# A change to a kernel

A Trainium2 kernel in Tile for eight cores. Each change is traced through the code before it is run; then its result is given, and at the end why.

## The inputs

From the reference program:

~~~python
D_MODEL = 1024
BATCH = 1
SEQ = 256
DEPTH = 2
GRID_W = 64
CTX_LEN = 256
RMS_EPS = 1e-6
ROPE_BASE = 10000.0
N_MOD = 6
RET_HEADS = 4
RET_DK = 64
RET_DV = 128
RET_CHUNK = 128
CONV_WIDTH = 512
MLA_HEADS = 8
MLA_Q_RANK = 384
MLA_KV_RANK = 256
MLA_NOPE = 64
MLA_ROPE = 32
MLA_V = 64
ATTN_BLOCK = 128
N_BRANCH = 3
N_EXPERTS = 16
N_GROUPS = 4
EXPERTS_PER_GROUP = N_EXPERTS // N_GROUPS
TOP_K = 2
D_EXPERT = 512
IN_SIZES = (RET_HEADS * RET_DK, RET_HEADS * RET_DK, RET_HEADS * RET_DV, RET_HEADS * RET_DV,
            CONV_WIDTH, CONV_WIDTH, CONV_WIDTH, MLA_Q_RANK, MLA_KV_RANK, MLA_ROPE, N_BRANCH * D_MODEL)
IN_COLS = sum(IN_SIZES)
kernel_name = "hybrid_retention_conv_mla_moe_dit"
~~~

The reference program's inputs, by name, type and shape, before any split over the cores:

~~~text
x: bfloat16 [1, 256, 1024]
c: bfloat16 [1, 1024]
ctx: bfloat16 [1, 256, 1024]
c_ctx: bfloat16 [1024]
w_ada: bfloat16 [2, 1024, 6144]
b_ada: bfloat16 [2, 6144]
norm1: bfloat16 [2, 1024]
norm2: bfloat16 [2, 1024]
w_in: bfloat16 [2, 1024, 6816]
ret_decay: bfloat16 [2, 2, 4]
ret_gn: bfloat16 [2, 512]
w_ret_o: bfloat16 [2, 512, 1024]
conv_w: bfloat16 [2, 512, 3]
w_conv_o: bfloat16 [2, 512, 1024]
mla_q_norm: bfloat16 [2, 384]
w_uq: bfloat16 [2, 384, 768]
mla_kv_norm: bfloat16 [2, 256]
w_ukv: bfloat16 [2, 256, 1024]
w_mla_o: bfloat16 [2, 512, 1024]
w_out: bfloat16 [2, 1024, 1024]
w_router: bfloat16 [1024, 16]
router_bias: bfloat16 [16]
w1: bfloat16 [2, 16, 1024, 512]
w3: bfloat16 [2, 16, 1024, 512]
w2: bfloat16 [2, 16, 512, 1024]
final_norm: bfloat16 [1024]
~~~

## The kernel

This version passes the check below. Parts that the changes do not touch are left out, as marked.

~~~python
import numpy as np
import concourse.bass as bass
from concourse import mybir
F32 = mybir.dt.float32
BF = mybir.dt.bfloat16
F16 = mybir.dt.float16
OP = mybir.AluOpType
AF = mybir.ActivationFunctionType
AX = mybir.AxisListType
EPS = 1e-6
SLOTS = (128, 96)
GROUPS = [list(range(8))]
ALL = ("core_a", "core_b", "hbm")
def dump(nc, name, ap):
    pass
def input_shard_spec():
    return {
        "w_ada": (None, None, ALL),
        "b_ada": (None, ALL),
        "w1": (None, ALL, None, None),
        "w3": (None, ALL, None, None),
        "w2": (None, ALL, None, None),
    }
def _rope_pair(ang):
    c = np.concatenate([np.cos(ang), np.cos(ang)], -1)
    s = np.concatenate([-np.sin(ang), np.sin(ang)], -1)
    return c, s
# ... lines 28 to 48 left out
def kernel(tc, ins, outs):
    nc = tc.nc
    V, S, G, T = nc.vector, nc.scalar, nc.gpsimd, nc.tensor
# ... lines 52 to 65 left out
    sl_np = np.concatenate([u_np, np.ones((128, 1, 128)), np.tile(tt_, (128, 1))[:, None], d_np], axis=1)
# ... lines 67 to 74 left out
    def after(inst, prev):
        tc.add_manual_dep(inst.ins, prev.ins.name, mybir.DependencyInfo(mybir.DependencyClass.Sync, mybir.DependencyReason.DATA),
                          reason="paced load")
    paced = []
    pace = [3]
    def load(out, in_, depth=None, gate=None):
        i = nc.sync.dma_start(out=out, in_=in_)
        depth = depth or pace[0]
        if len(paced) >= depth:
            after(i, paced[-depth])
        if gate is not None:
            after(i, gate)
        paced.append(i)
        return i
    def exchange(out, in_, **pat):
        with tc.collective(replica_groups=GROUPS, shared_outs=[out], sems=1) as cc:
            (recv,) = cc.sems
            inc = cc.remote_dma_broadcast_einops(out, in_, remote_sem=recv, **pat)
            cc.wait_inc(recv, inc, acquire=[out])
    def exchange_parts(parts, **pat):
        with tc.collective(replica_groups=GROUPS, shared_outs=[o for p in parts for o, _ in p], sems=len(parts)) as cc:
            incs = [sum(cc.remote_dma_broadcast_einops(o, i, remote_sem=sem, **pat) for o, i in p) for p, sem in zip(parts, cc.sems)]
            for p, sem, inc in zip(parts, cc.sems, incs):
                cc.wait_inc(sem, inc, acquire=[o for o, _ in p])
    from contextlib import ExitStack
    with ExitStack() as es:
        es.enter_context(tc.manual_schedule(engines={mybir.EngineType.SP}))
        cpool = es.enter_context(tc.sbuf_pool(name="const", bufs=1))
        wpool = es.enter_context(tc.sbuf_pool(name="wts", bufs=1))
        moep = es.enter_context(tc.sbuf_pool(name="moe", bufs=4))
        apool = es.enter_context(tc.sbuf_pool(name="act", bufs=1))
        tp = es.enter_context(tc.sbuf_pool(name="tmp", bufs=2))
        psb = es.enter_context(tc.psum_pool(name="psb", bufs=5))
        pst = es.enter_context(tc.psum_pool(name="pst", bufs=2))
        pss = es.enter_context(tc.psum_pool(name="pss", bufs=1))
        def big():
            return psb.tile([128, 512], F32, name="big")
        def trp():
            return pst.tile([128, 1024], BF, name="trp")
        def trh():
            return pst.tile([128, 1024], F16, name="trp")
        def small():
            return pss.tile([128, 512], F32, name="small")
        vrow = cpool.tile([28, 128], BF, name="vrow")
# ... lines 119 to 121 left out
        eye = cpool.tile([128, 128], F32, name="eye")
        nc.sync.dma_start(out=eye[:], in_=id_d[:, :])
        wada = [None, None]
        def load_ada(l, gate=None, free=False):
            wada[l] = wpool.tile([128, 8, 768], BF, name="wada", tag="wada")
            src = ins["w_ada"][l].rearrange("(k p) c -> p k c", p=128)
            for q in range(4):
                load(wada[l][:, 2 * q:2 * q + 2, :], src[:, 2 * q:2 * q + 2, :], gate=gate if q == 0 else None, depth=99 if free else 3)
        xt = apool.tile([128, 4, 1024], BF, name="xt", tag="bufA")
# ... lines 131 to 133 left out
        nrow = cpool.tile([56, 128], BF, name="nrow")
# ... lines 135 to 138 left out
        W = [dict(), dict()]
        def load_in(l, gate=None):
            w = W[l]
            wi = ins["w_in"][l].rearrange("(k p) c -> p k c", p=128)
            w["lat"] = wpool.tile([128, 8, 128], BF, name="wlat", tag="wlat")
            w["kv"] = wpool.tile([128, 8, 192], BF, name="wkv", tag="wkv")
            w["qg"] = wpool.tile([128, 8, 192], BF, name="wqg", tag="wqg")
            w["conv"] = wpool.tile([128, 8, 3, 128], BF, name="wconv", tag="wconv")
            load(w["lat"][:], wi[:, :, bass.ds(pid * 128 + 3072, 128)], gate=gate)
            load(w["kv"][:, :, 0:64], wi[:, :, bass.ds(hd_ * 64 + 256, 64)])
            load(w["kv"][:, :, 64:192], wi[:, :, bass.ds(hd_ * 128 + 512, 128)])
            load(w["qg"][:, :, 0:64], wi[:, :, bass.ds(hd_ * 64, 64)])
            load(w["qg"][:, :, 64:192], wi[:, :, bass.ds(hd_ * 128 + 1024, 128)])
        def load_conv(l, bs=(2, 1, 0), gate=None):
            w = W[l]
            wi = ins["w_in"][l].rearrange("(k p) c -> p k c", p=128)
            for b in bs:
                load(w["conv"][:, :, b, :], wi[:, :, bass.ds(hd_ * 128 + (1536 + 512 * b), 128)], gate=gate)
        def load_mid(l):
            w = W[l]
            w["uq"] = wpool.tile([128, 3, 192], BF, name="wuq", tag="wuq")
            w["ukv"] = wpool.tile([128, 2, 256], BF, name="wukv", tag="wukv")
            load(w["uq"][:], ins["w_uq"][l].rearrange("(k p) c -> p k c", p=128)[:, :, bass.ds(hd_ * 192, 192)])
            load(w["ukv"][:], ins["w_ukv"][l].rearrange("(k p) c -> p k c", p=128)[:, :, bass.ds(hd_ * 256, 256)])
            w["cw"] = wpool.tile([128, 3], BF, name="cw", tag="cw", bufs=2)
            w["gn"] = wpool.tile([128, 128], BF, name="gnr", tag="gnr")
            load(w["gn"][:], ins["ret_gn"][l][bass.ds(hd_ * 128, 128)].partition_broadcast(128))
            load(w["cw"][:], ins["conv_w"][l][bass.ds(hd_ * 128, 128), :])
        def load_gate(l, gate=None):
            w = W[l]
            wi = ins["w_in"][l].rearrange("(k p) c -> p k c", p=128)
            w["gate"] = wpool.tile([128, 8, 3, 128], BF, name="wgate", tag="wgate")
            for b in range(3):
                load(w["gate"][:, :, b, :], wi[:, :, bass.ds(pid * 128 + (3744 + 1024 * b), 128)], gate=gate if b == 0 else None)
        def load_bo(l, gate=None):
            w = W[l]
            w["bo"] = wpool.tile([128, 3, 4, 128], BF, name="wbo", tag="wbo")
            for b, nm in enumerate(("w_ret_o", "w_conv_o", "w_mla_o")):
                load(w["bo"][:, b], ins[nm][l].rearrange("(k p) c -> p k c", p=128)[:, :, bass.ds(pid * 128, 128)], gate=gate if b == 0 else None)
        def load_out(l, gate=None):
            W[l]["out"] = wpool.tile([128, 8, 1024], BF, name="wout", tag="wout")
            for q in range(8):
                load(W[l]["out"][:, q], ins["w_out"][l].rearrange("(k p) c -> p k c", p=128)[:, q], gate=gate if q == 0 else None)
        def load_moe(l, gate=None):
            W[l]["w1"], W[l]["w3"] = [], []
            for e in range(2):
                for nm in ("w1", "w3"):
                    t = moep.tile([128, 8, 512], BF, name="moew", tag="moew")
                    for q in range(4):
                        load(t[:, 2 * q:2 * q + 2], ins[nm][l, e].rearrange("(k p) c -> p k c", p=128)[:, 2 * q:2 * q + 2],
                             gate=gate if q == 0 else None)
                    W[l][nm].append(t)
        def load_w2(l, gate=None):
            t = wpool.tile([128, 2, 4, 1024], BF, name="w2", tag="wout")
            for e in range(2):
                for q in range(4):
                    load(t[:, e, q], ins["w2"][l, e].rearrange("(k p) c -> p k c", p=128)[:, q], gate=gate if e + q == 0 else None)
            W[l]["w2"] = t
        rd = cpool.tile([128, 2, 2], BF, name="rd")
        nc.scalar.dma_start(out=rd[:], in_=ins["ret_decay"][:, :, bass.ds(hd_, 1)].rearrange("l d o -> l (d o)").partition_broadcast(128))
        tdt = cpool.tile([128, 4, 2, 128], F16, name="tdt")
        load(tdt[:], dt_d[bass.ds(half, 1)].rearrange("o p a t c -> (o p) a t c"))
        late = {}
        def load_rest(gate):
            load_in(0, gate=gate)
            tst = cpool.tile([128, 256], F32, name="tst")
            load(tst[:], st_d[:, :])
            thf = cpool.tile([128, 512], F32, name="thf")
            load(thf[:], hf_d[bass.ds(half, 1)].rearrange("o p c -> (o p) c"))
            load_mid(0)
            load_conv(0, bs=(2, 1))
            late.update(tst=tst, thf=thf)
        def load_rest2(gate):
# ... lines 212 to 214 left out
            wr = cpool.tile([128, 8, 16], BF, name="wr")
            load(wr[:], ins["w_router"].rearrange("(k p) e -> p k e", p=128))
            rb = cpool.tile([128, 16], BF, name="rb")
            load(rb[:], ins["router_bias"][:].partition_broadcast(128))
            xo = apool.tile([64, 1024], BF, name="xo", tag="f2b")
            load(xo[0:32, :], ins["x"][0][bass.ds(pid * 32, 32), :])
            load(xo[32:64, :], ins["ctx"][0][bass.ds(pid * 32, 32), :])
            tsl = cpool.tile([128, 6, 128], F16, name="tsl")
            load(tsl[:], sl_d[:, :, :])
            tsel = cpool.tile([16, 6, 128], F32, name="tsel")
            load(tsel[:], se_d[:, :, :])
            return wr, rb, xo, tsl, tsel
        idb = cpool.tile([128, 128], BF, name="idb")
        V.tensor_copy(idb[:], eye[:])
        idh = cpool.tile([128, 128], F16, name="idh")
        V.tensor_copy(idh[:], eye[:])
        onesb = cpool.tile([128, 128], F16, name="onesb")
        V.memset(onesb[:], 1.0)
        zero = cpool.tile([128, 128], F16, name="zero")
        V.memset(zero[:], 0.0)
        mhalf = cpool.tile([128, 1], F32, name="mhalf")
# ... lines 236 to 238 left out
        for l in range(2):
            rgs.append(cpool.tile([128, 8], F32, name=f"rgs{l}"))
            rt8.append(cpool.tile([128, 8], F32, name=f"rt8_{l}"))
            V.memset(rgs[l][:], -1e30)
            V.memset(rt8[l][:], -2e30)
        def rsqrt_of(out, in_, scale, eps, affine=True):
            p, n = out.shape[0], out.shape[1]
            if affine:
                xx = tp.tile([128, 64], F32, name="rsq_x", tag="rsq_x")[:p, :n]
                V.tensor_scalar(xx, in_, scale, eps, OP.mult, OP.add)
            else:
                xx = in_
            return G.tensor_tensor(out, xx, mhalf[:p, 0:1].to_broadcast([p, n]), OP.pow)
        def warm(n, prev, lhs=None, rhs=None):
            t = big()
            for i in range(n):
                mm = T.matmul(t[:], lhsT=idh[:] if lhs is None else lhs, rhs=tsl[:, 0:4].rearrange("p a b -> p (a b)") if rhs is None else rhs,
                              start=True, stop=True)
                if i == 0 and prev is not None:
                    after(mm, prev)
        mods = [None, None]
        DER = [dict(), dict()]
        def ada(l):
# ... lines 262 to 267 left out
            mm = cpool.tile([128, 6, 2], F32, name=f"modmine{l}")
# ... lines 269 to 271 left out
            mods[l] = cpool.tile([128, 8, 12], F32, name=f"mods{l}")
            return mm_op, lambda: exchange(mods[l][:], mm[:].rearrange("p j s -> p (j s)"), repeat="R p f -> S p R f")
        def derive(l, gate=None):
            mv = mods[l][:].rearrange("p r (j s) -> p (r j) s", s=2)
            d = DER[l]
            for nm, idx, nrm in (("s1", 1, 0), ("s4", 4, 16)):
                d[nm] = cpool.tile([128, 8, 2], F32, name=f"{nm}_{l}")
                i = V.scalar_tensor_tensor(d[nm][:], mv[:, 8 * idx:8 * idx + 8, :], 1.0,
                                       nT[:, nrm + 8 * l:nrm + 8 * l + 8].unsqueeze(2).to_broadcast([128, 8, 2]),
                                       OP.add, OP.mult)
                if gate is not None:
                    after(i, gate)
            d["m2"] = cpool.tile([128, 8, 2], F32, name=f"m2_{l}")
            i = V.tensor_scalar(d["m2"][:], mv[:, 16:24, :], 0.5, None, OP.mult)
            if gate is not None:
                after(i, gate)
            d["b0"], d["b3"], d["m5"] = mv[:, 0:8, :], mv[:, 24:32, :], mv[:, 40:48, :]
        rb5 = cpool.tile([128, 16], F32, name="rb5")
        def router_weights(l, gate=None):
            d = DER[l]
            NS = 2 - l
            d["wr"] = cpool.tile([128, 8, 2, 16], F32, name="wr2", tag="wr2")
# ... lines 294 to 296 left out
            wrf = cpool.tile([128, 8, 16], F32, name="wrf", tag="wrf")
# ... lines 298 to 305 left out
            KK = (4, 2)[l]
            bt = small()
            T.matmul(bt[0:16, 0:128], lhsT=d["b3"].rearrange("p k s -> p (k s)"), rhs=eye[:], start=True, stop=True)
            b3t = tp.tile([16, 128], F32, name="b3t", tag="b3t", bufs=1)
            S.activation(b3t[:], bt[0:16, 0:128], AF.Copy)
            d["cb"] = cpool.tile([64, 16], F32, name="cb", tag="cb")
            V.tensor_copy(d["cb"][0:32 * NS], cp[0:32 * NS, 0:16])
            return b3t
        def shift_rows(l, b3t):
            d = DER[l]
            KK = (4, 2)[l]
            bp = big()
            for kk in range(KK):
                T.matmul(bp[:, 128 * kk:128 * kk + 128], lhsT=tsel[:, 4 * l + kk, :], rhs=b3t[:], start=True, stop=True)
            d["b3row"] = cpool.tile([128, 512], F16, name="b3row", tag="b3row")
            S.activation(d["b3row"][:, 0:128 * KK], bp[:, 0:128 * KK], AF.Copy)
        hT = apool.tile([128, 8, 2, 258], F16, name="hT", tag="hT")
        G.memset(hT[:, :, :, 0:1], 0.0)
        G.memset(hT[:, :, :, 257:258], 0.0)
        junk4 = apool.tile([128, 4, 1024], BF, name="junk4", tag="bufB")
        xss = cpool.tile([128, 4], F32, name="xss")
        xrs = cpool.tile([128, 4], F32, name="xrs")
# ... lines 328 to 335 left out
        vT = cpool.tile([128, 28], F32, name="vT")
        V.tensor_copy(vT[:], vps[:, 0:28])
        nT = cpool.tile([128, 50], F32, name="nT")
        sct = cpool.tile([128, 16], F32, name="sct")
        S.activation(sct[:], vT[:, 0:16], AF.Tanh, scale=0.5)
        V.scalar_tensor_tensor(sct[:], sct[:], 1.0, vT[:, 0:16], OP.add, OP.mult)
        scb = cpool.tile([128, 2, 2, 8], F16, name="scb")
# ... lines 343 to 347 left out
        ps = big()
        for t in range(4):
            T.matmul(ps[:, 128 * t:128 * t + 128], lhsT=xrs[:, t:t + 1].to_broadcast([128, 128]), rhs=eye[:], start=True, stop=True)
        rrow = apool.tile([128, 512], F32, name="rrow", tag="f2a")
        S.activation(rrow[:], ps[:], AF.Copy)
        xs0 = wpool.tile([128, 8, 512], F32, name="xs0", tag="wout")
# ... lines 354 to 366 left out
        nab = cpool.tile([128, 4], F32, name="nab")
        rdf = cpool.tile([128, 4], F32, name="rdf")
        lg = cpool.tile([128, 4], F32, name="lg")
# ... lines 370 to 376 left out
        def decay_mask(l, gate):
            dm = cpool.tile([128, 4, 128], F16, name=f"dm{l}")
            e1 = tp.tile([128, 2, 128], F32, name="dm_b", tag="cu", bufs=1)
            e2 = tp.tile([128, 2, 128], F32, name="dm_c", tag="cy", bufs=1)
# ... lines 381 to 384 left out
            a1 = tp.tile([128, 2, 128], F32, name="dm_a", tag="pxs", bufs=1)
# ... lines 386 to 392 left out
        LO_POOL = (0, 1, 2, 4)
        hlo = apool.tile([128, 8, 2, 258], F16, name="hlo", tag="xhT")
# ... lines 395 to 409 left out
        lsc = cpool.tile([128, 2, 8], F32, name="lsc")
        lsel = cpool.tile([128, 2, 1], F32, name="lsel")
# ... lines 412 to 415 left out
        def rope(out1, src, c_t, s_t, sel, shape):
            t1 = tp.tile([128, 128], F32, name="rope_t", tag="rope_t")
            t2 = tp.tile([128, 128], F32, name="rope_u", tag="rope_u")
# ... lines 419 to 428 left out
        def sel16(v, i):
            return v.rearrange("p g (a two e) -> p g a two e", two=2, e=8)[:, :, :, i, :]
        def sel64(v, i):
            return v[:, :, 32 * i:32 * i + 32]
        for l in range(2):
            w = W[l]
            d = DER[l]
            NS = 2 if l == 0 else 1
            SL = SLOTS[l]
            TQ = NS * 128
            TT = NS * 256
            TW = NS * 32
            HP = l == 0
            hs = [hT, hlo] if HP else [hT]
            NT = len(hs)
            PE_ORDER = tc.manual_schedule(engines={mybir.EngineType.PE})
            PE_ORDER.__enter__()
            hos = [apool.tile([128, 8, 2, 130], F16, name="hown", tag=("hown", "bufB")[u]) for u in range(NT)]
            def own_half(u, kk, eng):
                eng.tensor_copy(hos[u][:, kk].rearrange("p k s t -> p (k s) t"),
                                hs[u][:, kk].rearrange("p k s t -> p (k s) t")[:, :, bass.ds(half * 128, 130)])
# ... lines 450 to 463 left out
            latm = apool.tile([128, 2, 512], F16, name="latm", tag="latm")
            VA_ORDER = tc.manual_schedule(engines={mybir.EngineType.DVE, mybir.EngineType.Activation})
            VA_ORDER.__enter__()
            lsq = tp.tile([128, 512], F16, name="lsq", tag="pe")
# ... lines 468 to 475 left out
            lss = tp.tile([128, 4], F32, name="lss", tag="lss")
# ... lines 477 to 480 left out
            lats = [apool.tile([128, 8, 2, 256], F16, name="lat", tag="bufA")]
            if HP:
# ... lines 483 to 485 left out
                lats.append(wpool.tile([128, 8, 2, 256], F16, name="latlo", tag="wada"))
# ... lines 487 to 495 left out
            lsa = tp.tile([128, 8, 4], F32, name="lsa", tag="lsa")
            kvm = apool.tile([128, 2, 192], F16, name="kvm", tag="kvm")
            kvs = apool.tile([128, 2, 2, 192], F16, name="kvs", tag="kvs")
            kva = wpool.tile([128, 8, 2, 192], F16, name="kva", tag="wout")
            pairs_v = pskv[:, 0:384].rearrange("p (s c) -> p s c", s=2)
            with tc.collective(replica_groups=GROUPS, shared_outs=[lsa[:], kva[:]] + [t[:] for t in lats], sems=3) as cc:
# ... lines 502 to 509 left out
                POOL_ORDER = tc.manual_schedule(engines={mybir.EngineType.Pool})
# ... lines 511 to 514 left out
                mrs = tp.tile([128, 6], F32, name="mrs", tag="mrs")
                mrt = tp.tile([128, 6], F32, name="mrt", tag="mrt")
# ... lines 517 to 522 left out
                cwf = cpool.tile([128, 3], F32, name="cwf", tag="cwf")
                after(G.tensor_copy(cwf[:], w["cw"][:]), lss_op)
                w["cwf"] = cwf
                rq = apool.tile([128, NS, 64], F16, name="rq", tag="rq")
                psq = big()
                def qg_part(s):
                    for k in range(8):
                        for q in range(NT):
                            T.matmul(psq[:, 192 * s:192 * s + 192], lhsT=hos[q][:, k, s, 1:129], rhs=w["qg"][:, k, :],
                                     start=(k == 0 and q == 0), stop=(k == 7 and q == NT - 1))
                sg = apool.tile([128, NS, 128], F32, name="sg", tag="sg")
                def qg_heads():
                    v = psq[:, 0:192 * NS].rearrange("p (t c) -> p t c", t=NS)
                    rope([rq[:, 0:1, :]], v[:, 0:1, 0:64], thf[:, 256:320].unsqueeze(1), thf[:, 320:384].unsqueeze(1), sel64, (1, 64))
                    if NS == 2:
                        V.tensor_copy(rq[:, 1, :], v[:, 1, 0:64])
                def sg_heads():
                    v = psq[:, 0:192 * NS].rearrange("p (t c) -> p t c", t=NS)
                    S.activation(sg[:], v[:, :, 64:192], AF.Tanh, scale=0.5)
                    V.scalar_tensor_tensor(sg[:], sg[:], 1.0, v[:, :, 64:192], OP.add, OP.mult)
                nt = 4 + NS
                kq = apool.tile([64, 6, 128], F16, name="kq", tag="kq")
                def kq_turn():
                    tps = trh()
                    for t in range(4):
                        T.transpose(tps[0:64, 128 * t:128 * t + 128], kvs[:, t % 2, t // 2, 0:64], idh[:])
                    for s in range(NS):
                        T.transpose(tps[0:64, 512 + 128 * s:640 + 128 * s], rq[:, s, :], idh[:])
                    if NS == 2:
                        S.activation(kq[:, 0:nt, :].rearrange("p t c -> p (t c)"), tps[0:64, 0:128 * nt], AF.Copy)
                    else:
                        V.tensor_copy(kq[:, 0:nt, :].rearrange("p t c -> p (t c)"), tps[0:64, 0:128 * nt])
# ... lines 555 to 558 left out
                zrc = apool.tile([128, 2, TQ], F16, name="zrc", tag="zrc")
                cps = {}
                def conv_proj(b):
                    ps = big()
                    for k in range(8):
                        for q in range(NT):
                            T.matmul(ps[:, 0:NS * 130], lhsT=w["conv"][:, k, b, :], rhs=hos[q][:, k, 0:NS, :].rearrange("p s t -> p (s t)"),
                                     start=(k == 0 and q == 0), stop=(k == 7 and q == NT - 1))
                    cps[b] = ps[:, 0:NS * 130].rearrange("p (s t) -> p s t", s=NS)
                gt = apool.tile([128, 3, TT], F16, name="gt", tag="gt")
                gps = {}
                def gate_proj(b, k0=0, k1=8):
                    if k0 == 0:
                        gps[b] = big()
                    for k in range(k0, k1):
                        T.matmul(gps[b][:, 0:TT], lhsT=w["gate"][:, k, b, :], rhs=hT[:, k, 0:NS, 1:257], start=(k == 0), stop=(k == 7))
                    if k1 == 8:
                        S.activation(gt[:, b, :], gps[b][:, 0:TT], AF.Tanh, scale=0.5)
                cu = tp.tile([128, NS, 130], F32, name="cu", tag="cu", bufs=1)
                def conv_u():
                    V.tensor_tensor(cu[:], cps[1], pxs[:], OP.mult)
                def conv_z():
                    cy = tp.tile([128, NS, 128], F32, name="cy", tag="cy", bufs=1)
                    V.tensor_scalar(cy[:], cu[:, :, 0:128], w["cwf"][:, 0:1], None, OP.mult)
                    V.scalar_tensor_tensor(cy[:], cu[:, :, 1:129], w["cwf"][:, 1:2], cy[:], OP.mult, OP.add)
                    V.scalar_tensor_tensor(cy[:], cu[:, :, 2:130], w["cwf"][:, 2:3], cy[:], OP.mult, OP.add)
                    V.tensor_tensor(zrc[:, 1, :].rearrange("p (s t) -> p s t", s=NS), cy[:], cps[0][:, :, 1:129], OP.mult)
                conv_proj(2)
                pxs = tp.tile([128, NS, 130], F32, name="pxs", tag="pxs", bufs=1)
# ... lines 588 to 594 left out
            for u in range(NT):
                qo = apool.tile([128, 3, NS, 128], F16, name="qo", tag=f"qo{u}")
# ... lines 597 to 599 left out
            if l == 0:
                pace[0] = 99
                wr, rb, xo, tsl, tsel = load_rest2(lsa_in)
            load_out(l, gate=lsa_in)
            pace[0] = 3
            G.tensor_copy(kvs[:].rearrange("p h s c -> p h (s c)"), kva[:, bass.ds(hd_ * 2, 2)].rearrange("p h s c -> p h (s c)"))
            G.tensor_tensor(sg[:], sg[:], w["gn"][:].unsqueeze(1).to_broadcast([128, NS, 128]), OP.mult)
            kv2 = [apool.tile([128, 4, 2, 3, 64], F16, name="kv2", tag=f"kv2_{u}") for u in range(NT)]
# ... lines 608 to 626 left out
            qv = ps[:, 0:192 * NS].rearrange("p (g c) -> p g c", c=96)
            sps = small()
            for t in range(4):
                for u in range(NT):
                    T.matmul(sps[:, 32 * t:32 + 32 * t], lhsT=lats[u][0:32, 5, t // 2, 128 * (t % 2):128 * (t % 2) + 128],
                             rhs=idh[0:32, 0:32], start=(u == 0), stop=(u == NT - 1))
            if l == 0:
                load_ada(1)
            load_moe(l)
# ... lines 636 to 642 left out
            def q_heads(u):
                qT = apool.tile([96, 2 * NS, 128], F16, name="qT", tag=f"qT{u}")
                tps = trh()
                for g in range(2 * NS):
                    T.transpose(tps[0:96, 128 * g:128 * g + 128], qm2[u][:, g, :], idh[:])
                V.tensor_copy(qT[:].rearrange("p g c -> p (g c)"), tps[0:96, 0:256 * NS])
                qTs.append(qT)
            q32 = tp.tile([128, 2 * NS, 96], F32, name="q32", tag="q32", bufs=1)
            qm2 = [apool.tile([128, 2 * NS, 96], F16, name="qm", tag=f"qm{u}") for u in range(NT)]
            def kv_evac(u):
                ps = kvp[u]
                for t in range(2):
                    pv = ps[:, 256 * t:256 * t + 256].rearrange("p (h b c) -> p h b c", h=2, b=2)
                    tt = 2 * u + t
                    S.activation(kv2[0][:, tt, :, 0::2, :], pv, AF.Copy, scale=mrs[:, tt:tt + 1])
                    if HP:
                        for bb in range(2):
                            V.scalar_tensor_tensor(kv2[1][:, tt, :, 2 * bb, :], pv[:, :, bb, :], mrs[:, tt:tt + 1],
                                                   kv2[0][:, tt, :, 2 * bb, :], OP.mult, OP.subtract)
            kv_evac(0)
            if HP:
                for s in range(NS):
                    S.activation(q32[:, 2 * s:2 * s + 2, :], qv[:, 2 * s:2 * s + 2, :], AF.Copy, scale=mrs[:, 4 + s:5 + s])
                rope([q32[:, :, 64:96]], q32[:, :, 64:96], *qr_t, sel16, (2 * NS, 32))
                S.activation(qm2[0][:], q32[:], AF.Copy)
                G.tensor_tensor(qm2[1][:], q32[:], qm2[0][:], OP.subtract)
                r32 = tp.tile([128, 4, 32], F32, name="r32", tag="r32")
# ... lines 670 to 685 left out
            am = apool.tile([128, 6, 128], F16, name="am", tag="am")
            def ret_scores():
                ps = big()
                for t in range(4):
                    T.matmul(ps[:, 128 * t:128 * t + 128], lhsT=kq[:, t, :], rhs=kq[:, 4, :], start=True, stop=True)
                V.tensor_tensor(am[:, 0:4, :].rearrange("p t c -> p (t c)"), ps[:],
                                dmask[l][:].rearrange("p t c -> p (t c)"), OP.mult)
                if NS == 2:
                    ps = big()
                    for t in range(2):
                        T.matmul(ps[:, 128 * t:128 * t + 128], lhsT=kq[:, 2 + t, :], rhs=kq[:, 5, :], start=True, stop=True)
                    V.tensor_tensor(am[:, 4:6, :].rearrange("p t c -> p (t c)"), ps[:, 0:256],
                                    dmask[l][:, 0:2, :].rearrange("p t c -> p (t c)"), OP.mult)
            def k_heads(u):
                kT = apool.tile([96, 2, 512], F16, name="kT", tag=("b2a", "kT1")[u])
                tps = trh()
                for h in range(2):
                    for t in range(4):
                        T.transpose(tps[0:96, 512 * h + 128 * t:512 * h + 128 * t + 128],
                                    kv2[u][:, t, h].rearrange("p a c -> p (a c)")[:, 0:96], idh[:])
                    if h == 0:
                        V.tensor_copy(kT[:, 0, :], tps[0:96, 0:512])
                    else:
                        S.activation(kT[:, 1, :], tps[0:96, 512:1024], AF.Copy)
                kTs.append(kT)
# ... lines 711 to 722 left out
            zt = apool.tile([128, NS, 128], F16, name="zt", tag="zt")
            def ret_out():
# ... lines 725 to 730 left out
                yss = tp.tile([128, 2], F32, name="yss", tag="yss")
                yrs = tp.tile([128, 2], F32, name="yrs", tag="yrs")
                for s in range(NS):
                    junk = tp.tile([128, 128], BF, name="yjunk", tag="yjunk")
# ... lines 735 to 741 left out
            PQ = [(0, 0), (0, 1), (1, 0)] if HP else [(0, 0)]
            zm = apool.tile([128, TQ], F16, name="zm", tag="zm")
            ops = small()
            om = tp.tile([128, NS, 128], F16, name="om", tag="om")
# ... lines 746 to 748 left out
            def scores(i):
# ... lines 750 to 755 left out
                mx = tp.tile([128, 4], F32, name="mx", tag="mx", bufs=4)
                V.tensor_reduce(mx[:, 1:2], ps[:, 0:nk], AX.X, OP.max, negate=True)
                pe = tp.tile([128, 512], F16, name="pe", tag="pe")
# ... lines 759 to 761 left out
            def weigh(i):
                s, h = pairs[i]
                mx, pe, nk, k0 = soft[i]
                tps = trh()
                for t in range(nk // 128):
                    T.transpose(tps[:, 128 * t:128 * t + 128], pe[:, 128 * t:128 * t + 128], idh[:])
                pT = tp.tile([128, 512], F16, name="pT", tag="pT")
                V.tensor_copy(pT[:, 0:nk], tps[:, 0:nk])
                soft[i] = (mx, pT, nk, k0)
            def values(i):
                s, h = pairs[i]
                mx, pT, nk, k0 = soft[i]
                oc = 128 * s + 64 * h
                for t in range(nk // 128):
                    for u in range(NT):
                        T.matmul(ops[:, oc:oc + 64], lhsT=pT[:, 128 * t:128 * t + 128], rhs=kv2[u][:, k0 // 128 + t, h, 2, :],
                                 start=(t == 0 and u == 0), stop=(t == nk // 128 - 1 and u == NT - 1))
                om_ops.append(V.tensor_scalar(om[:, s, 64 * h:64 * h + 64], ops[:, oc:oc + 64], mx[:, 3:4], None, OP.mult))
            def om_turn():
                tps = trh()
                for s in range(NS):
                    T.transpose(tps[:, 128 * s:128 * s + 128], om[:, s, :], idh[:])
                return V.tensor_copy(zm[:], tps[:, 0:TQ])
# ... lines 785 to 807 left out
            zrca = apool.tile([128, 8, 2, TQ], F16, name="zrca", tag="bufB")
            zma = apool.tile([128, 8, TQ], F16, name="zma", tag="bufA")
            ZX = tc.collective(replica_groups=GROUPS, shared_outs=[zrca[:], zma[:]], sems=2)
# ... lines 811 to 834 left out
            if l == 0:
                x_own = apool.tile([128, 8, 64], F32, name="x_own", tag="x_own", bufs=2)
# ... lines 837 to 843 left out
            def branch(b):
                ps = big()
                for h in range(4):
                    src = zrca[:, 2 * h:2 * h + 2, b, :] if b < 2 else zma[:, 2 * h:2 * h + 2, :]
                    mm = T.matmul(ps[:, 0:TT], lhsT=w["bo"][:, b, h, :],
                             rhs=src.rearrange("p f (s t) -> p s f t", s=NS) if NS == 2 else src,
                             start=(h == 0), stop=(h == 3))
                last_mm[0] = mm
                return ps
            macc = apool.tile([128, TT], F32, name="macc", tag="f2a")
            m1 = apool.tile([128, TT], F32, name="m1", tag="f2b")
            mb = apool.tile([128, TT], F16, name="mb", tag="mb")
# ... lines 856 to 869 left out
            mo = apool.tile([128, 8, TW], F16, name="mo", tag="mo")
# ... lines 871 to 880 left out
            def per_tok(v):
                if NS == 2:
                    return v.rearrange("p k s -> p (k s)").unsqueeze(2).to_broadcast([128, 2 * v.shape[1], 32])
                return v[:, :, 0:1].to_broadcast([128, v.shape[1], 32])
            def ks(v):
                return v.rearrange("p k (s a) -> p (k s) a", s=NS) if NS == 2 else v
            xm = apool.tile([128, 8, TW], F32, name="xm", tag="xm")
            HALVES = (slice(0, 4), slice(4, 8))
# ... lines 889 to 891 left out
            NQ = 128 // TW
            KK = 8 // NQ
            dump(nc, f"xm{l}", xm[:])
            def row_rstd(xin, groups=1, bcast=False):
                sq = tp.tile([128, 8, 64], F16, name="sq", tag="sq", bufs=1)
# ... lines 897 to 899 left out
                P = TW * groups
# ... lines 901 to 903 left out
                rs = tp.tile([128, 1], F32, name="rs", tag="rs")
# ... lines 905 to 911 left out
            PE_ORDER = tc.manual_schedule(engines={mybir.EngineType.PE})
            PE_ORDER.__enter__()
            def clear(t):
                return T.matmul(t[:, 0:4 * SL], lhsT=zero[:], rhs=tsl[:, 0:4].rearrange("p a b -> p (a b)")[:, 0:4 * SL], start=True, stop=False)
# ... lines 916 to 920 left out
            h2 = apool.tile([128, KK, NQ, TW], F16, name="h2", tag="h2")
# ... lines 922 to 931 left out
            h2k = apool.tile([128, KK, 128], F16, name="h2k", tag="qT0")
            V.scalar_tensor_tensor(h2k[:].rearrange("p k f -> p (k f)"), tps[:, 0:128 * KK], rs[:, 0:1], d["b3row"][:, 0:128 * KK], OP.mult, OP.add)
            h2a = apool.tile([128, 8, KK, 128], F16, name="h2a", tag="xhT")
            N = TW
            lg2 = tp.tile([128, 16], F32, name="lg2", tag="lg2")
            V.scalar_tensor_tensor(lg2[:N], lgt[0:N, 0:16], rs[0:N, 0:1], d["cb"][0:N], OP.mult, OP.add)
            sco = tp.tile([128, 16], F32, name="sco", tag="sco")
            bia = tp.tile([128, 16], F32, name="bia", tag="bia")
# ... lines 940 to 942 left out
            prs = tp.tile([128, 4, 6], F32, name="prs", tag="prs")
# ... lines 944 to 950 left out
            gr2 = tp.tile([128, 8], F32, name="gr2", tag="gr2")
            V.match_replace(gr2[:N], t8[:N], gs[:N], 1e30)
            pen = tp.tile([128, 4], F32, name="pen", tag="pen")
            V.tensor_scalar(pen[:N], gr2[:N, 0:4], 1e29, 10.0, OP.subtract, OP.mult)
            msk = tp.tile([128, 16], F32, name="msk", tag="msk")
            V.tensor_tensor(msk[:N].rearrange("p (g e) -> p g e", g=4), b4, pen[:N].unsqueeze(2).to_broadcast([N, 4, 4]), OP.min)
            t8b = tp.tile([128, 8], F32, name="t8b", tag="t8b")
            V.max(t8b[:N], msk[:N])
            V.memset(t8b[:N, 2:8], -2e30)
            mr = tp.tile([128, 16], F32, name="mr", tag="mr")
            V.match_replace(mr[:N], t8b[:N], msk[:N], 1e30)
            den = tp.tile([128, 2], F32, name="den", tag="den")
            V.scalar_tensor_tensor(mr[:N], mr[:N], 1e29, sco[:N], OP.is_ge, OP.mult, accum_out=den[:N, 0:1])
            V.reciprocal(den[:N, 1:2], den[:N, 0:1])
            gw = tp.tile([128, 16], F16, name="gw", tag="gw")
            gw_op = V.tensor_scalar(gw[:N], mr[:N], den[:N, 1:2], None, OP.mult)
            dump(nc, f"gw{l}", gw[:N])
            gall = tp.tile([128, 8, 16], F16, name="gall", tag="gall")
            ga = tp.tile([128, 8, 2], F16, name="ga", tag="ga")
# ... lines 970 to 980 left out
            mk = tp.tile([128, 8, 2], F16, name="mk", tag="mk")
# ... lines 982 to 988 left out
            pos = tp.tile([128, 8, 2], F32, name="pos", tag="pos")
            warm(2, V.tensor_scalar(pos[:], mk[:], -4096.0, 4096.0, OP.mult, OP.add))
            V.tensor_tensor(pos[:], pos[:], pp[:, 0:16].rearrange("p (r e) -> p r e", e=2), OP.add)
            mall = tp.tile([128, 8, 16], F16, name="mall", tag="mall")
            V.tensor_scalar(mall[0:TW], gall[0:TW], 0.0, None, OP.is_gt)
            V.tensor_copy(ga[0:TW], gall[0:TW, :, bass.ds(pid * 2, 2)])
            cnt = tp.tile([1, 1], I32, name="cnt", tag="cnt")
            def count_slots():
                for r in range(8):
                    T.matmul(pp[0:32, 64:80], lhsT=tsl[0:TW, 2, 0:32], rhs=mall[0:TW, r, :], start=(r == 0), stop=(r == 7))
                V.tensor_reduce(cnt[:], pp[0:1, 64:80], AX.X, OP.max)
            fs = apool.tile([128, 8, TT], F16, name="fs", tag="bufB")
            ENG = [mybir.EngineType.PE, mybir.EngineType.Activation, mybir.EngineType.DVE, mybir.EngineType.Pool, mybir.EngineType.SP]
            def expert_pass(base):
                if base:
                    pb_ = tp.tile([128, 8, 2], F32, name="pos_b", tag="pos_b")
                    V.tensor_scalar(pb_[:], pos[:], -float(base), None, OP.add)
                else:
                    pb_ = pos
                pg = apool.tile([128, 2, 2048], F16, name="pg", tag="bufA")
                P = pg[:, 0, :].rearrange("p (r e c) -> p r e c", r=8, e=2)
                hg = pg[:, 1, :].rearrange("p (k e c) -> p k e c", k=8, e=2)
                pk = [big() for _ in range(4)] if base else pk0
                def place(k):
                    return pk[k // 2][:, 2 * SL * (k % 2):2 * SL * (k % 2) + 2 * SL]
                if base:
                    for t in pk:
                        clear(t)
                for r in range(8):
                    for e in range(2):
                        (G if r in (2, 4, 6) and e and not base else V).tensor_scalar(P[:, r, e, 0:SL], tsl[:, 3, 0:SL], pb_[:, r, e:e + 1], None, OP.is_equal)
                    for kk in range(KK):
                        for q in range(NQ):
                            rows = slice(TW * q, TW * q + TW)
                            T.matmul(place(q * KK + kk), lhsT=h2a[rows, r, kk, :], rhs=P[rows, r, :, 0:SL], start=False,
                                     stop=(r == 7 and (q * KK + kk) % 2 == 1))
                for k in range(4):
                    src = pk[k][:, 0:4 * SL].rearrange("p (k e c) -> p k e c", e=2, k=2)
                    if k % 2 == 0:
                        S.activation(hg[:, 2 * k:2 * k + 2, :, 0:SL], src, AF.Copy)
                    else:
                        V.tensor_copy(hg[:, 2 * k:2 * k + 2, :, 0:SL], src)
                if not base:
                    count_slots()
                gp = small()
                for e2 in range(2):
                    for r in range(8):
                        T.matmul(gp[0:SL, e2:e2 + 1], lhsT=P[0:TW, r, e2, 0:SL], rhs=ga[0:TW, r, e2:e2 + 1], start=(r == 0), stop=(r == 7))
                gsl = tp.tile([128, 2], F32, name="gsl", tag="gsl")
                V.tensor_scalar(gsl[0:SL], gp[0:SL, 0:2], 0.5, None, OP.mult)
                PT = apool.tile([128, 2, TT], F16, name="PT", tag="b2b")
                tps = trh()
                for e2 in range(2):
                    for r in range(8):
                        T.transpose(tps[0:SL, TT * e2 + TW * r:TT * e2 + TW * r + TW], P[0:TW, r, e2, 0:SL], idh[0:TW, 0:TW])
                S.activation(PT[0:SL].rearrange("p e t -> p (e t)"), tps[0:SL, 0:2 * TT], AF.Copy)
                hid = apool.tile([128, 2, 4, 128], F16, name="hid", tag="b2a")
                fsl = apool.tile([128, 2, 1024], F16, name="fsl", tag="hown")
                for e in range(2):
                    pa, pb = big(), big()
                    if e == 0:
                        for t in (pa, pb):
                            clear(t)
                        for k in range(8):
                            for m in range(4):
                                for t, nm in ((pa, "w1"), (pb, "w3")):
                                    T.matmul(t[:, SL * m:SL * m + SL], lhsT=w[nm][e][:, k, 128 * m:128 * m + 128],
                                             rhs=hg[:, k, e, 0:SL], start=False, stop=(k == 7 and m == 3))
                    else:
                        for t, nm in ((pa, "w1"), (pb, "w3")):
                            for m in range(4):
                                for k in range(8):
                                    T.matmul(t[:, SL * m:SL * m + SL], lhsT=w[nm][e][:, k, 128 * m:128 * m + 128],
                                             rhs=hg[:, k, e, 0:SL], start=(k == 0), stop=(k == 7))
                    sa = tp.tile([128, 512], F16, name="sa", tag="pe")
                    S.activation(sa[:, 0:4 * SL], pa[:, 0:4 * SL], AF.Tanh, scale=0.5)
                    V.scalar_tensor_tensor(sa[:, 0:4 * SL], sa[:, 0:4 * SL], 1.0, pa[:, 0:4 * SL], OP.add, OP.mult)
                    first[0] = V.tensor_tensor(hid[:, e, :, 0:SL], sa[:, 0:4 * SL].rearrange("p (m c) -> p m c", m=4),
                                    pb[:, 0:4 * SL].rearrange("p (m c) -> p m c", m=4), OP.mult)
                for e in range(2):
                    for hh in range(2):
                        ps = big()
                        for m in range(4):
                            T.matmul(ps[0:SL, :], lhsT=hid[:, e, m, 0:SL], rhs=w["w2"][:, e, m, 512 * hh:512 * hh + 512],
                                     start=(m == 0), stop=(m == 3))
                        if hh == 0:
                            S.activation(fsl[0:SL, e, 0:512], ps[0:SL, :], AF.Copy, scale=gsl[0:SL, e:e + 1])
                        else:
                            V.tensor_scalar(fsl[0:SL, e, 512:1024], ps[0:SL, :], gsl[0:SL, e:e + 1], None, OP.mult)
                for c in range(8):
                    ps = big()
                    for e in range(2):
                        pass_mm[0] = T.matmul(ps[:, 0:TT], lhsT=fsl[0:SL, e, 128 * c:128 * c + 128], rhs=PT[0:SL, e, :], start=(e == 0), stop=(e == 1))
                    if base > SL:
                        V.tensor_tensor(fs[:, c, :], ps[:, 0:TT], fs[:, c, :], OP.add)
                    elif c % 2 == 0:
                        S.activation(fs[:, c, :], ps[:, 0:TT], AF.Copy)
                    else:
                        V.tensor_copy(fs[:, c, :], ps[:, 0:TT])
            first, pass_mm = [None], [None]
            expert_pass(0)
            PE_ORDER.__exit__(None, None, None)
            over = nc.values_load(cnt[0:1, 0:1], engines=ENG, min_val=0, max_val=512)
            pass_done, pass_end = first[0], pass_mm[0]
            if l == 0:
# ... lines 1094 to 1097 left out
                derive(1, gate=pass_done)
            def send(fr):
                exchange_parts([[(fr[:, pc], fs[:, 2 * pc:2 * pc + 2, :]) for pc in range(2 * hf, 2 * hf + 2)] for hf in range(2)],
                               rearrange="R p c (S t) -> S p R c t")
            def sum_up(fr):
                sums = [big(), big()]
                for hf in range(2):
                    for r in range(8):
                        T.matmul(sums[hf][:, 0:4 * TW].rearrange("p (a c t) -> p a c t", a=2, c=2), lhsT=idh[:], rhs=fr[:, 2 * hf:2 * hf + 2, r],
                                 start=(r == 0), stop=(r == 7))
                return sums
            def add_f(out, fr):
                sums = sum_up(fr)
                if out is not xm and l == 0:
                    warm(3, None)
                for hf in range(2):
                    kk = slice(4 * hf, 4 * hf + 4)
                    t = out[:, kk, :] if out is not xm else tp.tile([128, 4, TW], F32, name="fadd", tag="pxs", bufs=1)[:]
                    i = V.tensor_tensor(ks(t), ks(sums[hf][:, 0:4 * TW].rearrange("p (k c) -> p k c", k=4)), per_tok(d["m5"][:, kk]), OP.mult)
                    V.tensor_tensor(out[:, kk, :], t, xm[:, kk, :], OP.add)
                return i
            xnew = apool.tile([128, 8, TW], F32, name="xnew", tag="x_own", bufs=2)
            fr = apool.tile([128, 4, 8, 2, TW], F16, name="fr", tag="hT")
            send(fr)
            def more_passes(base):
                if base < TT:
                    with tc.If(over > base):
                        expert_pass(base)
                        more_passes(base + SL)
            def overflow():
                expert_pass(SL)
                more_passes(2 * SL)
                fr2 = apool.tile([128, 4, 8, 2, TW], F16, name="fr2", tag="bufA")
                send(fr2)
                add_f(xm, fr2)
            if l == 0:
                with tc.If(over > SL):
                    overflow()
                PE_ORDER = tc.manual_schedule(engines={mybir.EngineType.PE})
# ... lines 1137 to 1140 left out
                PE_END = PE_ORDER
# ... lines 1142 to 1144 left out
                xs = apool.tile([128, 8, TW], F32, name="xs", tag="f2a")
                V.tensor_tensor(ks(xs[:]), ks(xnew[:]), per_tok(d1["s1"][:]), OP.mult)
                h1 = apool.tile([128, 8, TW], F16, name="h1", tag="h2")
# ... lines 1148 to 1152 left out
                hT = apool.tile([128, 8, 2, 258], F16, name="hT", tag="hT")
# ... lines 1154 to 1159 left out
            else:
                def final(xnew):
                    PE_ORDER = tc.manual_schedule(engines={mybir.EngineType.PE})
                    PE_ORDER.__enter__()
                    warm(6, pass_mm[0])
                    add_f(xnew, fr)
                    xs = apool.tile([128, 8, TW], F16, name="xs", tag="f2a")
                    V.tensor_tensor(xs[:], xnew[:], nT[:, 32:40].unsqueeze(2).to_broadcast([128, 8, TW]), OP.mult)
                    rs = row_rstd(xnew[:])
                    tps = trh()
                    for k in range(8):
                        T.transpose(tps[0:32, 128 * k:128 * k + 128], xs[:, k, :], idh[:])
                    oo = apool.tile([32, 2, 512], BF, name="oo", tag="f2b")
                    S.activation(oo[:, 0], tps[0:32, 0:512], AF.Copy, scale=rs[0:32])
                    V.tensor_scalar(oo[:, 1], tps[0:32, 512:1024], rs[0:32], None, OP.mult)
                    oall = [apool.tile([32, 8, 512], BF, name="oall", tag="bufA"), wpool.tile([32, 8, 512], BF, name="oall", tag="wada")]
# ... lines 1176 to 1180 left out
                with tc.If(over > SL):
                    overflow()
                    final(apool.tile([128, 8, TW], F32, name="xnew", tag="x_own", bufs=2))
~~~

## The check

Each version is built for the chip and then run in the instruction-level simulator with its race detector on. The run must end, and the outputs must be finite and agree with the reference within bounds. A version can fail by a data race, a semaphore race, a deadlock, NaN or inf, wrong values, a read of memory that it has not written, or a refusal by the build. The simulator fills memory that was never written with NaN and refuses most reads of bytes that still belong to an earlier tile. Tile gives a tile its slot at its first write; tiles of one tag take their slots in the order in which the code first writes them, while other ready work may be reordered; a deadlock over slots is found when the kernel is built. The race detector takes semaphore waits and drains, with what follows from them, as order. Queue order serves between TensorE's matmuls and transposes, except in the row-tile case below; on another engine it does not order a compute instruction's write after an earlier compute instruction's read, whatever the distance. It also counts as data races, when nothing orders them, two engines on one PSUM bank and 32-partition quadrant, reads included; two matmuls from different row tiles of one tiling mode into one bank and quadrant; and two Pool instructions in which different Q7 cores both read or both write the same 16 partitions, the cores being counted from each operand's start partition. A wait on an engine's compute instruction covers its earlier compute instructions. Most reads of SBUF or PSUM bytes last written under another tensor's name are refused, padding included.

## Change 1, to the kernel above

~~~diff
--- before.py
+++ after.py
@@ -136,7 +136,7 @@
             src_ = ins[nm_] if nm_ != "final_norm" else ins[nm_][:].unsqueeze(0)
             n_ = src_.shape[0] * src_.shape[1] // 128
             load(nrow[r0_:r0_ + n_, :], src_.rearrange("l (k p) -> (l k) p", p=128))
-        W = [dict(), dict()]
+        W = [dict(w1=[], w3=[]), dict(w1=[], w3=[])]
         def load_in(l, gate=None):
             w = W[l]
             wi = ins["w_in"][l].rearrange("(k p) c -> p k c", p=128)
@@ -179,14 +179,13 @@
             W[l]["out"] = wpool.tile([128, 8, 1024], BF, name="wout", tag="wout")
             for q in range(8):
                 load(W[l]["out"][:, q], ins["w_out"][l].rearrange("(k p) c -> p k c", p=128)[:, q], gate=gate if q == 0 else None)
-        def load_moe(l, gate=None):
-            W[l]["w1"], W[l]["w3"] = [], []
-            for e in range(2):
+        def load_moe(l, es=(0, 1), gate=None):
+            for e in es:
                 for nm in ("w1", "w3"):
                     t = moep.tile([128, 8, 512], BF, name="moew", tag="moew")
                     for q in range(4):
                         load(t[:, 2 * q:2 * q + 2], ins[nm][l, e].rearrange("(k p) c -> p k c", p=128)[:, 2 * q:2 * q + 2],
-                             gate=gate if q == 0 else None)
+                             gate=gate if e + q == 0 and nm == "w1" else None)
                     W[l][nm].append(t)
         def load_w2(l, gate=None):
             t = wpool.tile([128, 2, 4, 1024], BF, name="w2", tag="wout")
@@ -632,7 +631,7 @@
                              rhs=idh[0:32, 0:32], start=(u == 0), stop=(u == NT - 1))
             if l == 0:
                 load_ada(1)
-            load_moe(l)
+            load_moe(l, (0, 1) if l == 0 else (1,))
             kr_t = tst[:, 0:128].rearrange("p (t c) -> p t c", t=4), tst[:, 128:256].rearrange("p (t c) -> p t c", t=4)
             qr_t = thf[:, 0:64 * NS].rearrange("p (g c) -> p g c", c=32), thf[:, 128:128 + 64 * NS].rearrange("p (g c) -> p g c", c=32)
             if NS == 2:
@@ -1028,20 +1027,21 @@
                         S.activation(hg[:, 2 * k:2 * k + 2, :, 0:SL], src, AF.Copy)
                     else:
                         V.tensor_copy(hg[:, 2 * k:2 * k + 2, :, 0:SL], src)
-                if not base:
-                    count_slots()
-                gp = small()
-                for e2 in range(2):
-                    for r in range(8):
-                        T.matmul(gp[0:SL, e2:e2 + 1], lhsT=P[0:TW, r, e2, 0:SL], rhs=ga[0:TW, r, e2:e2 + 1], start=(r == 0), stop=(r == 7))
+                PT = apool.tile([128, 2, TT], F16, name="PT", tag="b2b")
                 gsl = tp.tile([128, 2], F32, name="gsl", tag="gsl")
-                V.tensor_scalar(gsl[0:SL], gp[0:SL, 0:2], 0.5, None, OP.mult)
-                PT = apool.tile([128, 2, TT], F16, name="PT", tag="b2b")
-                tps = trh()
-                for e2 in range(2):
-                    for r in range(8):
-                        T.transpose(tps[0:SL, TT * e2 + TW * r:TT * e2 + TW * r + TW], P[0:TW, r, e2, 0:SL], idh[0:TW, 0:TW])
-                S.activation(PT[0:SL].rearrange("p e t -> p (e t)"), tps[0:SL, 0:2 * TT], AF.Copy)
+                def slot_views():
+                    if not base:
+                        count_slots()
+                    gp = small()
+                    for e2 in range(2):
+                        for r in range(8):
+                            T.matmul(gp[0:SL, e2:e2 + 1], lhsT=P[0:TW, r, e2, 0:SL], rhs=ga[0:TW, r, e2:e2 + 1], start=(r == 0), stop=(r == 7))
+                    V.tensor_scalar(gsl[0:SL], gp[0:SL, 0:2], 0.5, None, OP.mult)
+                    tps = trh()
+                    for e2 in range(2):
+                        for r in range(8):
+                            T.transpose(tps[0:SL, TT * e2 + TW * r:TT * e2 + TW * r + TW], P[0:TW, r, e2, 0:SL], idh[0:TW, 0:TW])
+                    S.activation(PT[0:SL].rearrange("p e t -> p (e t)"), tps[0:SL, 0:2 * TT], AF.Copy)
                 hid = apool.tile([128, 2, 4, 128], F16, name="hid", tag="b2a")
                 fsl = apool.tile([128, 2, 1024], F16, name="fsl", tag="hown")
                 for e in range(2):
@@ -1065,6 +1065,8 @@
                     V.scalar_tensor_tensor(sa[:, 0:4 * SL], sa[:, 0:4 * SL], 1.0, pa[:, 0:4 * SL], OP.add, OP.mult)
                     first[0] = V.tensor_tensor(hid[:, e, :, 0:SL], sa[:, 0:4 * SL].rearrange("p (m c) -> p m c", m=4),
                                     pb[:, 0:4 * SL].rearrange("p (m c) -> p m c", m=4), OP.mult)
+                    if e == 0:
+                        slot_views()
                 for e in range(2):
                     for hh in range(2):
                         ps = big()
@@ -1084,18 +1086,18 @@
                     elif c % 2 == 0:
                         S.activation(fs[:, c, :], ps[:, 0:TT], AF.Copy)
                     else:
-                        V.tensor_copy(fs[:, c, :], ps[:, 0:TT])
-            first, pass_mm = [None], [None]
+                        fs_op[0] = V.tensor_copy(fs[:, c, :], ps[:, 0:TT])
+            first, pass_mm, fs_op = [None], [None], [None]
             expert_pass(0)
             PE_ORDER.__exit__(None, None, None)
-            over = nc.values_load(cnt[0:1, 0:1], engines=ENG, min_val=0, max_val=512)
-            pass_done, pass_end = first[0], pass_mm[0]
+            pass_done, pass_end, fs_done = first[0], pass_mm[0], fs_op[0]
             if l == 0:
                 load_in(1)
                 load_conv(1)
                 load_mid(1)
                 load_gate(1)
                 derive(1, gate=pass_done)
+            over = nc.values_load(cnt[0:1, 0:1], engines=ENG, min_val=0, max_val=512)
             def send(fr):
                 exchange_parts([[(fr[:, pc], fs[:, 2 * pc:2 * pc + 2, :]) for pc in range(2 * hf, 2 * hf + 2)] for hf in range(2)],
                                rearrange="R p c (S t) -> S p R c t")
@@ -1133,6 +1135,9 @@
             if l == 0:
                 with tc.If(over > SL):
                     overflow()
+                pace[0] = 99
+                load_moe(1, (0,), gate=fs_done)
+                pace[0] = 3
                 PE_ORDER = tc.manual_schedule(engines={mybir.EngineType.PE})
                 PE_ORDER.__enter__()
                 warm(6, None)
~~~

### Trace

1. The diff, hunk by hunk.
 - `W` starts with empty `w1` and `w3` lists for both layers.
 - `load_moe` takes `es`, stops resetting the lists, and gates only the first w1 chunk of expert 0. It touches tag `moew`, 4 slots.
 - The mid-layer call loads both experts at l=0 and only expert 1 at l=1.
 - `count_slots`, the `gp`/`gsl` work and the `PT` transposes move into `slot_views`. This touches one `pss` bank, one `pst` bank, and tags `b2b` and `gsl`.
 - `slot_views()` runs after expert 0's `hid` write.
 - `fs_op[0]` records the odd-c vector copies.
 - `values_load` moves behind the layer-1 loads and `derive(1)`.
 - After the layer-0 `If`, `load_moe(1, (0,), gate=fs_done)` runs at pace 99.

2. List contents. Does `w[nm][e]` still index the right expert?
 - At l=0, `load_moe(0, (0, 1))` appends e0 then e1 to each list.
 - For layer 1, the call after the `If` appends e0 to `W[1]["w1"]` and `W[1]["w3"]`. The later call with `(1,)` appends e1.
 - Both lists end as [e0, e1]. The sources are `ins[nm][l, e]` with the matching l and e. The two lists per layer are separate literals, so no aliasing arises.

3. Slots of `moew`.
 - Layer 0 writes w1e0, w3e0, w1e1, w3e1, which fills four slots.
 - Layer 1's w1e0 and w3e0 come fifth and sixth; w1e1 and w3e1 come seventh and eighth. SP is under `manual_schedule`, so the first writes keep code order.
 - The fifth needs the readers of a layer-0 tile to be finished, including those of `expert_pass(SL)` and later passes in the `If`. All of these precede the new call in the program, and a release depends on all accessors.
 - Could the fifth load wait on something behind it on SP? Layer-0 experts need only layer-0 loads, which SP issued earlier. There is no cycle.
 - The seventh and eighth likewise need only layer-0 readers. The tile dependency covers the overwrite, not the gate alone.

4. The thinner gate. w3's first chunk no longer carries a gate.
 - With `nm == "w1"` and `e + q == 0`, the wait on `fs_done` stands in front of the first DMA on SP, and seven more follow it in queue order. Their correctness does not rest on the gate, since the slot release orders each overwrite behind its readers.
 - `fs_done` is `fs_op[0]` taken directly after `expert_pass(0)`. In that call base is 0, so `base > SL` is false. c = 1, 3, 5, 7 take the last branch, and the value is the c=7 copy, never None. Copies recorded later inside the `If` do not change `fs_done`.
 - The gate therefore names an instruction outside the conditional block.

5. Pacing. With `pace[0] = 99`, `load` evaluates `paced[-99]` only when 99 entries exist, so the index is legal. The target is an earlier load on the same queue. Returning to 3 makes the next load wait on an earlier one of these eight. Each points backwards, so no cycle appears.

6. Order in `expert_pass`, PE first. Old: hg matmuls, count, gp, transposes, e0, e1. New: hg matmuls, e0, count, gp, transposes, e1.
 - `big` has 5 slots. `pk` takes 4 and `pa` the fifth. `pb` needs a `pk` bank back, which is released by its evacuation into `hg`. Those evacuations depend only on the place matmuls, already ahead on PE. `clear(pb)` waits for that, and nothing behind it on PE is needed.
 - For e=1, two more banks are required. `pk` banks 2 to 4 are free after evacuation, so this closes without relying on `slot_views`.

7. The single `small` bank. Does `gp` deadlock against `pp`?
 - `count_slots` writes `pp[0:32, 64:80]`, then `V.tensor_reduce(cnt...)` reads it. `gp = small()` is first written after that, as before.
 - In the code the reduce now follows expert 0's `hid` product. That product needs PE's e0 matmuls and the Tanh, all earlier.
 - PE then waits at the first gp matmul for the reduce. The chain ends in work already issued.
 - `pp` simply lives longer, through e0. No `small()` call stands in the printed e0 block, so nothing asks for its bank early.

8. PSUM bits and collisions.
 - The count group runs r=0..7 with `start` at r=0 only, in one region. Its clear covers the bank in quadrant 0, and clears bits, not data.
 - `gp` runs e2=0 completely, then e2=1, so no two groups stay open together.
 - Expert 0's cleared groups in `pa` and `pb` end at `k == 7 and m == 3`, before `slot_views`, and live in other banks. Expert 1 starts each m with `start=(k == 0)` and finishes it before the next m.
 - In `slot_views` the row-limited matmuls at partitions 0:TW write `pp`, `gp` and `tps`, never `pa` or `pb`. Two engines on one bank remain ordered through the tile dependencies.

9. `PT` and `gsl`.
 - `PT = apool.tile(...)` is called before `hid`, but its slot is given at its first write, the Activation copy inside `slot_views`. Tags `b2b`, `b2a` and `hown` differ from one another.
 - `gsl` is written at rows 0:SL and read at `gsl[0:SL, e:e + 1]` in the second e loop, after the call. `PT[0:SL, e, :]` is read in the c loop, later still.
 - For l=0, transposes fill columns 256e or 512e by formula: `TT` = 512, `TW` = 64, giving 512·e2 + 64·r, up to column 1024. For l=1, `TT` = 256 and `TW` = 32, up to 512. The copy reads `0:2 * TT`, exactly what was written.
 - `P` and `ga` are unchanged after their writes. `hg` and `P` share tile `pg`, still live.
 - In an overflow pass, `base` is nonzero, so the call skips the count but still fills both views.

10. `trh` has two slots. One is taken in `slot_views`; earlier ones have their printed reader copies earlier in the program. Tag `pe` in `tp` has two slots, for sa of e0 and e1. On Activation, the PT copy stands between the two Tanh calls. It waits for the transposes, which wait for `gp`'s bank and `P`, not for e1.

11. `values_load` later.
 - `cnt` is written in `slot_views` during `expert_pass(0)`, before the load on every schedule.
 - SP now issues the layer-1 loads first. Could one wait for something behind `over`? `wlat`, `wkv`, `wqg`, `wconv`, `wuq`, `wukv`, `gnr` and `wgate` serve the projections and branches of layer 0, all before the expert pass, and `cw` has two slots.
 - `derive(1)` still waits on `pass_done`, the e=1 `hid` product, and now stands before the load in the code. It reads `mods[1]`, whose writing lines in `ada` are partly left out, but nothing makes that depend on `over`.
 - The `If` still follows the load.

12. The exchange. `send(fr)` precedes the `If` and the new loads, and needs `fs`, as before. The loads touch only `moew` tiles, which no remote write names. An SP wait on `fs_done` cannot hold back the DVE copy it waits for, nor the expert pass feeding it.

13. Weighing. No fault has followed from a step. The riskiest access is the layer-1 expert-0 load into slots that layer-0 passes, the overflow included, may still read. It is closed by the tile release over all accessors, with `load_moe(1, (0,), gate=fs_done)` placed after the `If`. Next is `gp` on the single bank, closed by the reduce in `count_slots`. The forecast is a pass, with remaining doubt in the left-out lines.

Verdict before the run: it passes the check (chance of passing: 85 in 100).

### Result

The version passed the check.

## Why change 1 passed

A near version deadlocked:

~~~text
concourse.bass_interp.DeadlockException: Deadlock detected!
Tile hT_2862 (needed by I-2863, InstMemset from kernel.py::1159) is waiting for a slot of tag 'hT' (without tag= or offset=, a tile's tag is its name) of pool 'act' (bufs=1); all of that tag's slots are held by fr_1749.
Tile moew_1732 (needed by I-1733, InstDMACopy from kernel.py::81) is waiting for a slot of tag 'moew' (without tag= or offset=, a tile's tag is its name) of pool 'moe' (bufs=4); all of that tag's slots are held by moew_696, moew_701, moew_706, moew_711.
If the tiles on a line above must be live at the same time, raise bufs= for their tag or give some of them another tag.
[cut]
~~~

From that version to this one:

~~~diff
--- before.py
+++ after.py
@@ -1091,6 +1091,5 @@
             expert_pass(0)
             PE_ORDER.__exit__(None, None, None)
-            over = nc.values_load(cnt[0:1, 0:1], engines=ENG, min_val=0, max_val=512)
-            pass_done, pass_end = first[0], pass_mm[0]
+            pass_done, pass_end, fs_done = first[0], pass_mm[0], fs_op[0]
             if l == 0:
                 load_in(1)
@@ -1098,8 +1097,6 @@
                 load_mid(1)
                 load_gate(1)
-                pace[0] = 99
-                load_moe(1, (0,), gate=fs_op[0])
-                pace[0] = 3
                 derive(1, gate=pass_done)
+            over = nc.values_load(cnt[0:1, 0:1], engines=ENG, min_val=0, max_val=512)
             def send(fr):
                 exchange_parts([[(fr[:, pc], fs[:, 2 * pc:2 * pc + 2, :]) for pc in range(2 * hf, 2 * hf + 2)] for hf in range(2)],
@@ -1139,4 +1136,7 @@
                 with tc.If(over > SL):
                     overflow()
+                pace[0] = 99
+                load_moe(1, (0,), gate=fs_done)
+                pace[0] = 3
                 PE_ORDER = tc.manual_schedule(engines={mybir.EngineType.PE})
                 PE_ORDER.__enter__()
~~~

The easiest place to break is the load of layer 1's first expert into `moew`. `moep` has `bufs=4`, and layer 0 fills all four slots with w1 and w3 of both experts. Those tiles are read by `expert_pass(0)` and again by the passes that `overflow()` writes inside `with tc.If(over > SL)`.

The rule comes from the Tile description and the code: a tile's slot is released only after all its accessors, and SP keeps code order because `tc.manual_schedule` names it. Here `load_moe(1, (0,), gate=fs_done)` stands after the `If`, so every reader it needs is earlier in program order, taken branch included.

The near version put the same load in front of `derive(1, gate=pass_done)`, before the `If`. Its message shows the result: `moew_1732`, needed by `I-1733`, an `InstDMACopy`, waits while `moew_696`, `moew_701`, `moew_706` and `moew_711` hold all four slots. Their last readers lie in the `If`. SP is one of the engines in `ENG` for `values_load`, so the `If` likely needs SP, which is stuck at that load; the message does not print this edge. The `hT_2862` wait on `fr_1749` is likely a consequence: layer 0's read of `fr` is on lines left out, and it presumably stands after the `If`. Tile found this at build, so nothing reached a chip.

The trace in hindsight. The forecast was right. Step 3 decided it: it counts the fifth and sixth `moew` tiles, includes the readers in `expert_pass(SL)`, and notes that all precede the new call. Step 13 names the same access as the riskiest.

Recounted: eight chunk loads for layer 1's expert 0, `4 + 4`; transposes end at column 512 + 448 + 64 = 1024 for l=0 and 256 + 224 + 32 = 512 for l=1.

Step 7 rests on left-out lines: the allocation of `pp` is not printed. Step 11 rests partly on left-out readers of the layer-0 weights. The pass settles for this build that neither deadlocks.

To carry over. When a prefetch on an engine held to code order moves earlier, list every reader of the slots it refills, those inside a later `tc.If` included, and check that each of them stands before the load in the program or depends neither on the load nor on work behind it on that engine.
